# Triple-buffered projection staging tile in the mixer, with reordered rounding, weight look-ahead and sink matmul

A Trainium2 kernel in raw Bass, reviewed for correctness before it was run.

## The reference

~~~python
import jax, jax.numpy as jnp
from jax import lax
import numpy as np
D_MODEL = 1024
BATCH = 1
SEQ = 512
DEPTH = 2
CTX_LEN = 256
GRID_W = 64
HEAD_DIM = 64
A_HEADS = 6
A_KV_HEADS = 2
B_HEADS = 6
B_KV_HEADS = 2
C_GROUPS = 4
C_GROUP_DIM = 64
A_Q = A_HEADS * HEAD_DIM
A_KV = A_KV_HEADS * HEAD_DIM
B_Q = B_HEADS * HEAD_DIM
B_KV = B_KV_HEADS * HEAD_DIM
C_WIDTH = C_GROUPS * C_GROUP_DIM
MIX_WIDTH = A_Q + B_Q + C_WIDTH
D_IN = A_Q + 2 * A_KV + B_Q + 2 * B_KV + C_WIDTH
WINDOW = 128
BLOCK = 128
D_FF = 2816
ROPE_THETA = 10000.0
NORM_EPS = 1e-6
N_MOD = 9
NEG_INF = -1e30
kernel_name = "hybrid_window_axial_fourier_macaron_dit"
def rms_norm(x, g):
    xf = x.astype(jnp.float32)
    y = xf * lax.rsqrt(jnp.mean(xf * xf, axis=-1, keepdims=True) + NORM_EPS)
    return (y * g.astype(jnp.float32)).astype(x.dtype)
def modulate(x, shift, scale):
    return x * (1 + scale) + shift
def swiglu(x, w_gate, w_up, w_down):
    return (jax.nn.silu(x @ w_gate) * (x @ w_up)) @ w_down
def axial_rope_angles(length):
    t = jnp.arange(length)
    row = (t // GRID_W).astype(jnp.float32)
    col = (t % GRID_W).astype(jnp.float32)
    half = HEAD_DIM // 2
    inv = ROPE_THETA ** (-jnp.arange(0, half, 2, dtype=jnp.float32) / half)
    return row[:, None] * inv, col[:, None] * inv
def _rotate_half(x, ang):
    n2 = x.shape[-1] // 2
    cos = jnp.cos(ang)[:, None, :]
    sin = jnp.sin(ang)[:, None, :]
    x1, x2 = x[..., :n2], x[..., n2:]
    return jnp.concatenate([x1 * cos - x2 * sin, x2 * cos + x1 * sin], axis=-1)
def apply_axial_rope(x, ang_row, ang_col):
    xf = x.astype(jnp.float32)
    half = HEAD_DIM // 2
    out = jnp.concatenate([_rotate_half(xf[..., :half], ang_row),
                           _rotate_half(xf[..., half:], ang_col)], axis=-1)
    return out.astype(x.dtype)
def split_mixer_inputs(u):
    bn, length = u.shape[:2]
    sizes = (A_Q, A_KV, A_KV, B_Q, B_KV, B_KV, C_WIDTH)
    idx = [int(i) for i in np.cumsum(sizes)[:-1]]
    qa, ka, va, qb, kb, vb, uf = jnp.split(u, idx, axis=-1)
    heads = lambda t: t.reshape(bn, length, -1, HEAD_DIM)
    return heads(qa), heads(ka), heads(va), heads(qb), heads(kb), heads(vb), uf
def window_attention_latent(q, k, v, k_ctx, v_ctx, sink):
    bn, length = q.shape[:2]
    nb = length // BLOCK
    g = A_HEADS // A_KV_HEADS
    span = BLOCK + 2 * WINDOW
    scale = HEAD_DIM ** -0.5
    qb = q.reshape(bn, nb, BLOCK, A_KV_HEADS, g, HEAD_DIM)
    pad = ((0, 0), (WINDOW, WINDOW), (0, 0), (0, 0))
    kp, vp = jnp.pad(k, pad), jnp.pad(v, pad)
    def band(t):
        return jnp.concatenate(
            [t[:, s:s + length].reshape(bn, nb, BLOCK, A_KV_HEADS, HEAD_DIM) for s in (0, BLOCK, 2 * BLOCK)],
            axis=2)
    kb, vb = band(kp), band(vp)
    s_band = jnp.einsum('bnqkgd,bnskd->bnkgqs', qb, kb, preferred_element_type=jnp.float32) * scale
    s_ctx = jnp.einsum('bnqkgd,bskd->bnkgqs', qb, k_ctx, preferred_element_type=jnp.float32) * scale
    qpos = jnp.arange(nb)[:, None, None] * BLOCK + jnp.arange(BLOCK)[None, :, None]
    kpos = jnp.arange(nb)[:, None, None] * BLOCK - WINDOW + jnp.arange(span)[None, None, :]
    valid = (jnp.abs(kpos - qpos) <= WINDOW) & (kpos >= 0) & (kpos < length)
    s_band = jnp.where(valid[None, :, None, None], s_band, NEG_INF)
    sink_l = jnp.broadcast_to(sink.astype(jnp.float32).reshape(1, 1, A_KV_HEADS, g, 1, 1),
                              s_band.shape[:-1] + (1,))
    p = jax.nn.softmax(jnp.concatenate([s_band, s_ctx, sink_l], axis=-1), axis=-1)
    lc = k_ctx.shape[1]
    p_band = p[..., :span].astype(v.dtype)
    p_ctx = p[..., span:span + lc].astype(v.dtype)
    o = (jnp.einsum('bnkgqs,bnskd->bnqkgd', p_band, vb)
         + jnp.einsum('bnkgqs,bskd->bnqkgd', p_ctx, v_ctx))
    return o.reshape(bn, length, A_Q)
def global_attention_latent(q, k, v, k_ctx, v_ctx):
    bn, length = q.shape[:2]
    nb = length // BLOCK
    g = B_HEADS // B_KV_HEADS
    scale = HEAD_DIM ** -0.5
    qb = q.reshape(bn, nb, BLOCK, B_KV_HEADS, g, HEAD_DIM).transpose(1, 0, 2, 3, 4, 5)
    def one_block(qblk):
        s_lat = jnp.einsum('bqkgd,bskd->bkgqs', qblk, k, preferred_element_type=jnp.float32) * scale
        s_ctx = jnp.einsum('bqkgd,bskd->bkgqs', qblk, k_ctx, preferred_element_type=jnp.float32) * scale
        p = jax.nn.softmax(jnp.concatenate([s_lat, s_ctx], axis=-1), axis=-1).astype(v.dtype)
        return (jnp.einsum('bkgqs,bskd->bqkgd', p[..., :length], v)
                + jnp.einsum('bkgqs,bskd->bqkgd', p[..., length:], v_ctx))
    o = lax.map(one_block, qb)
    return o.transpose(1, 0, 2, 3, 4, 5).reshape(bn, length, B_Q)
def ctx_attention(q, k, v, sink=None):
    bn, lc, hq, _ = q.shape
    hk = k.shape[2]
    g = hq // hk
    qg = q.reshape(bn, lc, hk, g, HEAD_DIM)
    s = jnp.einsum('bqkgd,bskd->bkgqs', qg, k, preferred_element_type=jnp.float32) * (HEAD_DIM ** -0.5)
    if sink is not None:
        sink_l = jnp.broadcast_to(sink.astype(jnp.float32).reshape(1, hk, g, 1, 1), s.shape[:-1] + (1,))
        s = jnp.concatenate([s, sink_l], axis=-1)
    p = jax.nn.softmax(s, axis=-1)[..., :lc].astype(v.dtype)
    o = jnp.einsum('bkgqs,bskd->bqkgd', p, v)
    return o.reshape(bn, lc, hq * HEAD_DIM)
def fourier_mix(u, w_four):
    bn, length = u.shape[:2]
    ug = u.astype(jnp.float32).reshape(bn, length, C_GROUPS, C_GROUP_DIM)
    f = jnp.fft.fft2(ug, axes=(1, 3), norm='ortho').real.astype(u.dtype)
    return jnp.einsum('blgc,gcd->blgd', f, w_four).reshape(bn, length, C_WIDTH)
def trunk_layer(h, hc, c, c_ctx, p, ang_row, ang_col, update_ctx):
    mod = (jax.nn.silu(c) @ p['w_ada'] + p['b_ada'])[:, None, :]
    mod_c = jax.nn.silu(c_ctx) @ p['w_ada'] + p['b_ada']
    s1, sc1, g1, s2, sc2, g2, s3, sc3, g3 = jnp.split(mod, N_MOD, axis=-1)
    s1c, sc1c, g1c, s2c, sc2c, g2c, s3c, sc3c, g3c = jnp.split(mod_c, N_MOD, axis=-1)
    h = h + 0.5 * g1 * swiglu(modulate(rms_norm(h, p['g_ffn1']), s1, sc1), p['w1_gate'], p['w1_up'], p['w1_down'])
    hc = hc + 0.5 * g1c * swiglu(modulate(rms_norm(hc, p['g_ffn1']), s1c, sc1c), p['w1_gate'], p['w1_up'], p['w1_down'])
    qa, ka, va, qb, kb, vb, uf = split_mixer_inputs(modulate(rms_norm(h, p['g_mix']), s2, sc2) @ p['w_in'])
    qa_c, ka_c, va_c, qb_c, kb_c, vb_c, uf_c = split_mixer_inputs(
        modulate(rms_norm(hc, p['g_mix']), s2c, sc2c) @ p['w_in'])
    qb, kb = rms_norm(qb, p['g_qn']), rms_norm(kb, p['g_kn'])
    qb_c, kb_c = rms_norm(qb_c, p['g_qn']), rms_norm(kb_c, p['g_kn'])
    qa, ka = apply_axial_rope(qa, ang_row, ang_col), apply_axial_rope(ka, ang_row, ang_col)
    qb, kb = apply_axial_rope(qb, ang_row, ang_col), apply_axial_rope(kb, ang_row, ang_col)
    o = jnp.concatenate([
        window_attention_latent(qa, ka, va, ka_c, va_c, p['sink']),
        global_attention_latent(qb, kb, vb, kb_c, vb_c),
        fourier_mix(uf, p['w_four']),
    ], axis=-1) @ p['w_out']
    h = h + g2 * o
    h = h + 0.5 * g3 * swiglu(modulate(rms_norm(h, p['g_ffn2']), s3, sc3), p['w2_gate'], p['w2_up'], p['w2_down'])
    if update_ctx:
        oc = jnp.concatenate([
            ctx_attention(qa_c, ka_c, va_c, p['sink']),
            ctx_attention(qb_c, kb_c, vb_c),
            fourier_mix(uf_c, p['w_four']),
        ], axis=-1) @ p['w_out']
        hc = hc + g2c * oc
        hc = hc + 0.5 * g3c * swiglu(modulate(rms_norm(hc, p['g_ffn2']), s3c, sc3c),
                                     p['w2_gate'], p['w2_up'], p['w2_down'])
    return h, hc
def setup_inputs(seed: int = 0) -> dict:
    key = jax.random.key(seed)
    ks = jax.random.split(key, 24)
    f32 = jnp.float32
    nrm = lambda k, shape, s: jax.random.normal(k, shape, f32) * s
    gain = lambda k, shape: 1.0 + 0.02 * jax.random.normal(k, shape, f32)
    D, L = DEPTH, D_MODEL
    return {
        'x': nrm(ks[0], (BATCH, SEQ, D_MODEL), 1.0),
        'c': nrm(ks[1], (BATCH, D_MODEL), 1.0),
        'ctx': nrm(ks[2], (BATCH, CTX_LEN, D_MODEL), 1.0),
        'c_ctx': nrm(ks[3], (D_MODEL,), 1.0),
        'w_ada': nrm(ks[4], (D, L, N_MOD * L), 0.5 * L ** -0.5),
        'b_ada': nrm(ks[5], (D, N_MOD * L), 0.01),
        'g_ffn1': gain(ks[6], (D, L)),
        'g_mix': gain(ks[7], (D, L)),
        'g_ffn2': gain(ks[8], (D, L)),
        'w_in': nrm(ks[9], (D, L, D_IN), L ** -0.5),
        'g_qn': gain(ks[10], (D, HEAD_DIM)),
        'g_kn': gain(ks[11], (D, HEAD_DIM)),
        'sink': nrm(ks[12], (D, A_HEADS), 0.5),
        'w_four': nrm(ks[13], (D, C_GROUPS, C_GROUP_DIM, C_GROUP_DIM), C_GROUP_DIM ** -0.5),
        'w_out': nrm(ks[14], (D, MIX_WIDTH, L), MIX_WIDTH ** -0.5),
        'w1_gate': nrm(ks[15], (D, L, D_FF), L ** -0.5),
        'w1_up': nrm(ks[16], (D, L, D_FF), L ** -0.5),
        'w1_down': nrm(ks[17], (D, D_FF, L), D_FF ** -0.5),
        'w2_gate': nrm(ks[18], (D, L, D_FF), L ** -0.5),
        'w2_up': nrm(ks[19], (D, L, D_FF), L ** -0.5),
        'w2_down': nrm(ks[20], (D, D_FF, L), D_FF ** -0.5),
        'g_final': gain(ks[21], (L,)),
    }
def reference(x, c, ctx, c_ctx, w_ada, b_ada, g_ffn1, g_mix, g_ffn2, w_in, g_qn, g_kn, sink, w_four,
              w_out, w1_gate, w1_up, w1_down, w2_gate, w2_up, w2_down, g_final):
    length = x.shape[1]
    ang_row, ang_col = axial_rope_angles(length)
    h, hc = x, ctx
    for l in range(DEPTH):
        p = {
            'w_ada': w_ada[l], 'b_ada': b_ada[l], 'g_ffn1': g_ffn1[l], 'g_mix': g_mix[l], 'g_ffn2': g_ffn2[l],
            'w_in': w_in[l], 'g_qn': g_qn[l], 'g_kn': g_kn[l], 'sink': sink[l], 'w_four': w_four[l],
            'w_out': w_out[l], 'w1_gate': w1_gate[l], 'w1_up': w1_up[l], 'w1_down': w1_down[l],
            'w2_gate': w2_gate[l], 'w2_up': w2_up[l], 'w2_down': w2_down[l],
        }
        h, hc = trunk_layer(h, hc, c, c_ctx, p, ang_row, ang_col, update_ctx=(l < DEPTH - 1))
    return rms_norm(h, g_final)
_drawn_inputs = setup_inputs
def setup_inputs(seed=0):
    import zlib
    import numpy as np
    out = dict(_drawn_inputs(seed))
    spreads = {}
    factors = {'ctx': 2.857,
     'b_ada': 5.073,
     'g_ffn1': 8.0,
     'g_mix': 8.0,
     'g_ffn2': 8.0,
     'g_qn': 8.0,
     'g_kn': 8.0,
     'sink': 8.0,
     'g_final': 2.748}
    for name, (base, spread) in spreads.items():
        noise = np.random.default_rng([zlib.crc32(name.encode()), seed]).standard_normal(out[name].shape)
        drawn = base * np.exp(spread * noise) if base else spread * noise
        out[name] = __import__('jax').numpy.asarray(drawn.astype(out[name].dtype))
    for name, factor in factors.items():
        out[name] = (out[name] * factor).astype(out[name].dtype)
    return out
~~~

## The kernel before

This version passed the check below.

Parts that the change does not touch are left out, as marked.

~~~python
from contextlib import ExitStack
import numpy as np
import concourse.bass as bass
from concourse import mybir
F32 = mybir.dt.float32
F32R = mybir.dt.float32r
BF16 = mybir.dt.bfloat16
ALU = mybir.AluOpType
ACT = mybir.ActivationFunctionType
AX = mybir.AxisListType
P = 128
D_MODEL, SEQ, CTX, DEPTH, D_FF = 1024, 512, 256, 2, 2816
GRID_W, HD, N_MOD = 64, 64, 9
NORM_EPS, NEG_INF, ROPE_THETA = 1e-6, -1e30, 10000.0
TOK = SEQ + CTX
KD = D_MODEL // P
NF = D_FF // P
BOUNDS = (0, 5, 9, 13, 17, 22)
GROUPS = len(BOUNDS) - 1
ROOM = 5
PLAIN = 2
W_IN_TILES, W_OUT_TILES = 12, 8
PIECE = 4 * P
WHOLE_TILE = ((0, 4), (4, 8))
PIECES, RAWS, AHEAD = 5, 7, 4
SCALE = float(HD) ** -0.5
ADA_COLS = 384
FIRST_UNITS = 4
UC = ADA_COLS // P
FIRST_TILES = FIRST_UNITS * UC
EARLY = 2 * KD - FIRST_TILES
HALF = KD // 2
MODC = N_MOD * KD
MOD_TILES = DEPTH * MODC
KB, QB, KA, QA, VA, VB, UF = 0, (1, 2, 3), 4, (5, 6, 7), 8, 9, (10, 11)
ROPED = 8
P_RING, LAG = 4, 3
# ... lines 38 to 43 left out
X_STEPS = 2 * KD
# ... lines 45 to 154 left out
def build(nc, x_t, ctx_t, c_cols, c_rows, w_first, w_turned, b_ada, gains, g_final, qk_gain, sink, w_in, w_four, w_out,
# ... lines 156 to 159 left out
    with ctx:
        sem_of = {}
        def sem(name):
            sem_of[name] = ctx.enter_context(nc.semaphore(name))
# ... lines 164 to 227 left out
        sq_lat = sb("sq_lat", [P, 2, SEQ], F32, work + 57344)
        ada_junk_first = sb("ada_junk_first", [P, 2, D_MODEL], BF16, work + 61440)
        ada_junk = sb("ada_junk", [P, 2, D_MODEL], BF16, work + 75776)
        ada_rows = sb("ada_rows", [2, 2, ADA_COLS], F32, work + 83968)
        sq_ctx = sb("sq_ctx", [P, KD, CTX], F32, work)
        v2 = sb("v2", [P, 2, 6, 2 * P], F32R, work)
        qkh = sb("qkh", [P, 2, TOK], F32R, work + 12288)
        qkl = sb("qkl", [P, 2, TOK], F32R, work + 18432)
        roped = sb("roped", [P, 2, TOK], F32, work + 24576)
        rot = sb("rot", [P, 2, SEQ], F32, work + 30720)
        ucos = sb("ucos", [P, 2, SEQ], F32, work + 34816)
        rope_tab = sb("rope_tab", [P, 2, SEQ], F32, work + 38912)
        un = sb("un", [P, 2, TOK], F32, work + 43008)
        uf = sb("uf", [P, 2, TOK], F32, work + 49152)
        pos_lat = sb("pos_lat", [P, 4, SEQ + 1], F32, work + 55296)
        pos_ctx = sb("pos_ctx", [P, 2, CTX + 1], F32, work + 63520)
        fsum = sb("fsum", [P, 2, TOK], F32, work + 65600)
        fodd = sb("fodd", [P, 2, TOK // 2], F32, work + 71744)
        v1 = sb("v1", [P, 6, 2, 2 * P], F32, work + 75776)
        four = sb("four", [P, 2, 2 * P], F32, work + 88064)
        wf = sb("wf", [P, 2, P], F32, work + 90112)
        k2 = sb("k2", [P, 2, 2, TOK], F32R, work + 12288)
        q2 = sb("q2", [P, 2, 3, TOK], F32R, work + 24576)
        prob = sb("prob", [P, P_RING, TOK], F32, work + 43008)
        pth = sb("pth", [P, 2, 6, 3 * P], F32R, work + 55296)
# ... lines 253 to 255 left out
        scratch = nc.dram_tensor("qk_parts", [8, 2, P, TOK], F32).ap()
        ring = [ctx.enter_context(nc.psum_tensor(f"ring{i}", [P, 1024], F32)) for i in range(2)]
        row = ctx.enter_context(nc.psum_tensor("row", [P, 2048], F32))
# ... lines 259 to 305 left out
        CONSTS = 11
# ... lines 307 to 314 left out
        FFN_INDEX = {s["n"]: i for i, s in enumerate([s for s in stages if s["kind"] != "mix"])}
# ... lines 316 to 359 left out
        def _(sp):
# ... lines 361 to 403 left out
            for s in stages:
                layer, n = s["layer"], s["n"]
                if s["kind"] == "mix":
                    r0 = s["raw0"]
                    load_w(r0, 8)
                    sp.wait_ge(x_ready, X_STEPS * (n + 1))
                    sp.dma_start(rope_tab[:], rope).then_inc(tab_loaded, 16)
                    sp.wait_ge(wf_zeroed, layer + 1)
                    for g in range(4):
# ... lines 413 to 452 left out
                for unit in s["units"]:
# ... lines 454 to 457 left out
                    if unit == (3,) and n in plan.first_ada:
# ... lines 459 to 461 left out
                        load_ada(plan.first_ada[n] + 1)
            sp.wait_ge(stored[0], 32 * 4 * DEPTH)
            sp.wait_ge(stored[1], 32 * 4 * DEPTH)
            for p, (a, b, _, _) in enumerate(halves(SEQ)):
                for d in range(KD):
# ... lines 467 to 469 left out
        def pool_ffn(pool, s, sum_squares):
            n = s["n"]
            loaded = lambda r: pool.wait_ge(w_loaded[r % RAWS], 16 * (r // RAWS + 1))
            def sums(i):
                a11, a21, a22, a12 = range(s["raw_of"][i], s["raw_of"][i] + 4)
# ... lines 475 to 508 left out
        def _(pool):
            pool.memset(ones[:], 1.0).then_inc(consts_ready, 1)
            pool.memset(head_sel[:], 0.0).then_inc(consts_ready, 1)
            pool.memset(ident[:], 0.0).then_inc(consts_ready, 1)
            pool.memset(ident_b[:], 0.0).then_inc(consts_ready, 1)
            pool.memset(band_mask[:], 0.0).then_inc(consts_ready, 1)
# ... lines 515 to 545 left out
            for s in stages:
                layer, n, ow = s["layer"], s["n"], s["out_width"]
                if s["kind"] == "mix":
                    pool.wait_ge(x_ready, X_STEPS * (n + 1))
                    pool.memset(wf[:], 0.0).then_inc(wf_zeroed, 1)
                    pool.wait_ge(tab_loaded, 16 * (layer + 1))
                    for q in range(8):
                        g, sl, width = 8 * layer + q, q % 2, w_in_width(layer, q)
                        pool.wait_ge(rot_done, g + 1)
                        if q >= 2:
                            pool.wait_ge(qlo_done, g - 1)
                        if width == TOK:
                            pool.tensor_copy(roped[:, sl, SEQ:TOK], un[:, sl, SEQ:TOK])
                        pool.tensor_tensor(rot[:, sl], rot[:, sl], rope_tab[:, 1], ALU.mult).then_inc(rope_done, 1)
                        pool.wait_ge(rope_done, 2 * g + 1)
                        pool.tensor_tensor(roped[:, sl, 0:SEQ], rot[:, sl], ucos[:, sl], ALU.add).then_inc(rope_done, 1)
                    def split_out(k, issued):
                        pool.wait_ge(scaled_pool, (s["scores"] + issued) // 3 * 2 + max(0, issued % 3 - 1))
                        b, kv, q, g = s["tiles"][3 * k]
                        tr = s["scores"] // 3 + k
                        here, cols = slice(kv * HD, kv * HD + HD), slice(q * P, (q + 1) * P)
                        pool.wait_ge(osum_done, tr + 1)
                        o = osum[here, k % 2].rearrange("p (g q) -> p g q", q=P)
                        pool.tensor_copy(xh[here, 3 * b:3 * b + 3, cols], o).then_inc(ohi_done, 1)
                        pool.wait_ge(ohi_done, tr + 1)
# ... lines 571 to 574 left out
                    for i, (b, kv, q, g) in enumerate(s["tiles"]):
# ... lines 576 to 580 left out
                        pool.tensor_scalar(prob[:, i % P_RING, lo:TOK], prob[:, i % P_RING, lo:TOK], row_inv[:, i % 8:i % 8 + 1], None,
                                           ALU.mult).then_inc(scaled_pool, 1)
                        if g == 2 and i >= 11:
                            split_out(i // 3 - 3, i + 1)
# ... lines 585 to 591 left out
        def act_w_in(act, s, split_hi):
            layer = s["layer"]
            e0, q0 = W_IN_TILES * layer, 8 * layer
            act.preload_act_table(ACT.Sqrt)
            def round_qk(q):
                width = w_in_width(layer, q)
                act.wait_ge(rope_done, 2 * (q0 + q) + 2)
                if q0 + q >= 2:
                    act.wait_ge(stored[q % 2], 32 * ((q0 + q) // 2))
                act.activation(qkh[:, q % 2, 0:width], roped[:, q % 2, 0:width], ACT.Copy).then_inc(qhi_done, 1)
            def head_std(j):
                n_ = 2 * w_in_width(layer, j) // P
                act.wait_ge(bn_done, 4 * layer + j - KB + 1)
                if 4 * layer + j - KB >= 1:
                    act.wait_ge(brstd_done, 4 * layer + j - KB)
                act.activation(head_rms[:, 0:n_], side[:, 0:n_], ACT.Sqrt, bias=eps[:], scale=1.0 / HD).then_inc(bstd_done, 1)
            def round_values(b):
                for half, (a, n_) in enumerate(((0, 4), (4, 2))):
                    act.wait_ge(v_turned, 4 * layer + 2 * b + half + 1)
                    for kv, col in ((0, 0), (1, 3 * HD)):
                        last = act.activation(v2[:, b, a:a + n_, col:col + HD],
                                              bank[half][:, 0:n_ * P].rearrange("p (n f) -> p n f", f=P)[:, :, kv * HD:kv * HD + HD], ACT.Copy)
                    last.then_inc(vhi_done, 1)
            for j in range(W_IN_TILES):
                width = w_in_width(layer, j)
                if j > 0:
                    split_hi(s["tile"][j + 1], 2)
                if j == 6:
                    act.wait_ge(four_mm, layer + 1)
                    act.activation(four[:].rearrange("p c n -> p (c n)"), bank[0][:, 0:4 * P], ACT.Copy).then_inc(four_ready, 1)
                if j == UF[1]:
                    round_values(0)
                act.wait_ge(piece_used, s["tile"][j] + 2)
                if j in UF:
                    act.activation(uf[:, j % 2, 0:width], ring[j % 2][:, 0:width], ACT.Copy).then_inc(evac_done, 1)
                else:
                    if j >= 2:
                        act.wait_ge(rope_done, 2 * (q0 + j - 2) + 2)
                    last = act.activation(un[:, j % 2, 0:width], ring[j % 2][:, 0:width], ACT.Copy, scale=SCALE if j in QA else 1.0)
                    if j not in (KB,) + QB:
                        last.then_inc(evac_done, 1)
                    else:
                        if j > KB:
                            head_std(j - 1)
                        act.activation(acc[:, 0:width], ring[j % 2][:, 0:width], ACT.Square).then_inc(evac_done, 1)
                    if j == QB[2] + 1:
                        head_std(QB[2])
                        act.preload_act_table(ACT.Exp)
                if 0 <= j - 2 < ROPED:
                    round_qk(j - 2)
            round_values(1)
        def act_fourier(act, layer, between):
            for blk in (0, 2, 4):
                act.wait_ge(f1_done, 6 * layer + blk + 1)
                act.activation(v1[:, blk].rearrange("p c n -> p (c n)"), bank[0][:, 0:4 * P], ACT.Copy).then_inc(v1_even, 1)
            for c in range(2):
                wd = w_in_width(layer, UF[0])
                odd, wo = fourier_banks(c)[1], (SEQ + CTX) // 2 if wd == TOK else SEQ // 2
                if c == 0:
                    between()
                act.wait_ge(f2_done, 2 * layer + c + 1)
                act.activation(fodd[:, c, 0:wo], odd[:, 0:wo], ACT.Copy).then_inc(fodd_done, 1)
                if c == 0:
                    round_fourier(act, layer, 0)
        def round_fourier(act, layer, c):
            wd = w_in_width(layer, UF[0])
            act.wait_ge(fsum_done, 2 * layer + c + 1)
            act.activation(xh[:, 6 + c, 0:wd], fsum[:, c, 0:wd], ACT.Copy).then_inc(fhi_done, 1)
        def act_ffn(act, s, split_hi, add_shift, widen_rows, square_after):
            n, layer, width, p0 = s["n"], s["layer"], s["width"], s["pairs"]
# ... lines 662 to 664 left out
            round_late = rounds_late(s)
            def ahead(q):
                if q + AHEAD < end:
                    split_hi(q + AHEAD)
# ... lines 669 to 672 left out
            def round_product(i):
                act.wait_ge(prod_done, p0 + i + 1)
                act.activation(act_hi[:, at_of(i), 0:width], c1[:, 0:width], ACT.Copy).then_inc(ahi_done, 1)
            def round_turned(x):
                parts = t_parts(s)
                for p, (t1, c, a, b) in enumerate(parts):
# ... lines 679 to 686 left out
                    if x != 2:
                        act.activation(dst, src, ACT.Copy).then_inc(thi_done, 1)
                    else:
                        act.wait_ge(step_ready, FFN_INDEX[n] + 1)
# ... lines 691 to 696 left out
                add_shift(n, width, 1, k, shift)
            plain_silu(0)
            for j in range(1, 4):
                ahead(q + j)
            round_product(0)
            q = s["pair"][1]
            ahead(q)
            round_turned(0)
            ahead(q + 1)
            round_turned(1)
            plain_silu(1)
            ahead(q + 2)
            round_turned(2)
            ahead(q + 3)
            open_pair = 1
            for unit in s["units"][PLAIN:]:
                if len(unit) == 2:
                    g, d = unit
                    if (g, d) == (GROUPS - 1, 0):
                        act.preload_act_table(ACT.Sqrt)
                    for e in range(len(plan.parts(g))):
                        ahead(s["down"][unit] + e)
                    if open_pair is not None:
                        round_product(open_pair)
                        open_pair = None
                    if g == GROUPS - 1:
# ... lines 723 to 729 left out
                if k > 0:
                    act.wait_ge(comb_done, 3 * k)
                act.activation(m1[:, 0:w2], a_bank, ACT.Copy).then_inc(copy_done, 1)
                if open_pair is not None and not round_late:
                    round_product(open_pair)
                ahead(q + 1)
                act.wait_ge(piece_used, q + 2)
                act.activation(m5[:, 0:w2], c_bank, ACT.Copy).then_inc(copy_done, 1)
                ahead(q + 2)
                act.wait_ge(piece_used, q + 3)
                act.activation(u2[:, 0:w2], a_bank, ACT.Copy).then_inc(copy_done, 1)
                if open_pair is not None and round_late:
                    round_product(open_pair)
# ... lines 743 to 754 left out
        def _(act):
            def split_hi(first, count=1):
                for q in range(first, first + count):
# ... lines 758 to 769 left out
                    src = raw[:, r % RAWS] if r is not None else (s_one if sums % 4 == 1 else s_two)[:]
                    act.activation(weights(q, 0, cols)[0], src[:, 0:cols], ACT.Copy).then_inc(whi_ready, 1)
            def square(s, d, p, a, b):
                if d >= 2:
                    act.wait_ge(acc_done, sum_count(s, d - 2, p))
                act.activation(sq[:, d % 2, a:b], h[:, d, a:b], ACT.Square).then_inc(sq_done, 1)
            def std(n, width, p):
                a, b, o, _ = halves(width)[p]
                act.wait_ge(ssq_ready, 2 * n + p + 1)
                act.activation(rms[:, a // P:b // P], side[:, o:o + (b - a) // P], ACT.Sqrt, bias=eps[:],
                               scale=1.0 / D_MODEL).then_inc(std_done, 1)
            def widen(n, width):
                a, b, _, _ = halves(width)[1]
# ... lines 783 to 847 left out
            def read_row(u):
                act.wait_ge(ada_row_mm, u + 1)
                if u >= 2:
                    act.wait_ge(first_turned, u - 1)
                act.activation(ada_rows[:, u % 2], ring[0][0:2, u % 2 * SEQ:u % 2 * SEQ + ADA_COLS], ACT.Copy).then_inc(ada_row_read, 1)
            read_row(0)
            read_row(1)
# ... lines 855 to 877 left out
            for s in stages:
                layer, n, width, ow = s["layer"], s["n"], s["width"], s["out_width"]
                if s["kind"] == "mix":
                    act_w_in(act, s, split_hi)
                    tiles = s["tiles"]
                    for i in range(len(tiles) + LAG + 6):
# ... lines 884 to 888 left out
                        if 0 <= j < len(tiles):
# ... lines 890 to 898 left out
                            act.activation(pth[:, j // 3 % 2, 0:nb, g * P:(g + 1) * P],
                                           row[:, c0:c0 + nb * P].rearrange("p (n q) -> p n q", q=P), ACT.Copy).then_inc(pth_done, 1)
                        k = i - LAG - 5
                        if k >= 0 and k % 3 == 0 and k // 3 < len(tiles) // 3:
# ... lines 903 to 905 left out
                            act.wait_ge(pv_done, tr + 1)
                            act.activation(corr[here, k // 3 % 2], bank[0][there, 0:3 * P], ACT.Copy).then_inc(corr_done, 1)
                        if i < len(tiles):
                            b, kv, q, g = tiles[i]
# ... lines 910 to 932 left out
                    norm(n + 1, SEQ, None, None, s)
        def dve_w_in(dve, s, split_lo):
            layer = s["layer"]
            e0, q0 = W_IN_TILES * layer, 8 * layer
            def head_norm_rope(j):
                sl, width = j % 2, w_in_width(layer, j)
                if j < KA:
                    b = 4 * layer + j - KB
                    kq = 2 * layer + (1 if j == KB else 0)
                    if b == 0:
                        dve.wait_ge(qkg_ready, 1)
                    dve.wait_ge(head_spread, b + 1)
                    dve.scalar_tensor_tensor(out=un[:, sl, 0:width], in0=un[:, sl, 0:width], scalar=qkg[:, kq:kq + 1],
                                             in1=side[:, 0:width], op0=ALU.mult, op1=ALU.mult).then_inc(unorm_done, 1)
                    dve.wait_ge(unorm_done, b + 1)
                dve.wait_ge(evac_done, e0 + j + 1)
                if j == 0:
                    dve.wait_ge(tab_loaded, 16 * (layer + 1))
                dve.stream_shuffle(rot[:, sl], un[:, sl, 0:SEQ], [i ^ 16 for i in range(32)])
                dve.tensor_tensor(ucos[:, sl], un[:, sl, 0:SEQ], rope_tab[:, 0], ALU.mult).then_inc(rot_done, 1)
            def head_reciprocal(j):
                b, n_ = 4 * layer + j - KB, 2 * w_in_width(layer, j) // P
                dve.wait_ge(bstd_done, b + 1)
                dve.reciprocal(head_inv[:, 0:n_], head_rms[:, 0:n_]).then_inc(brstd_done, 1)
                dve.wait_ge(brstd_done, b + 1)
                if b >= 1:
                    dve.wait_ge(head_spread, b)
                dve.tensor_copy(rstd[:, 0:n_ * HD].rearrange("p (n f) -> p n f", f=HD),
                                head_inv[:, 0:n_].rearrange("p (n o) -> p n o", o=1).broadcast_to([P, n_, HD])).then_inc(bwide_done, 1)
            def rest_qk(q):
                width = w_in_width(layer, q)
                dve.wait_ge(qhi_done, q0 + q + 1)
                dve.tensor_tensor(qkl[:, q % 2, 0:width], roped[:, q % 2, 0:width], qkh[:, q % 2, 0:width].bitcast(F32),
                                  ALU.subtract).then_inc(qlo_done, 1)
# ... lines 967 to 987 left out
        def dve_fourier(dve, layer, between):
            for blk in (1, 3, 5):
                dve.wait_ge(f1_done, 6 * layer + blk + 1)
                dve.tensor_copy(v1[:, blk].rearrange("p c n -> p (c n)"), bank[1][:, 0:4 * P]).then_inc(v1_odd, 1)
            between()
            for c in range(2):
# ... lines 994 to 1008 left out
        def dve_attention(dve, s, split_lo):
            layer, tiles = s["layer"], s["tiles"]
            for i in range(len(tiles) + LAG + 6):
# ... lines 1012 to 1015 left out
                if i < len(tiles):
# ... lines 1017 to 1020 left out
                    dve.reduce_max(neg_max[:, i % 4:i % 4 + 1], ring[i % 2][:, lo:TOK], AX.X,
                                   negate=True).then_inc(nm_ready, 1)
                j = i - 1
                if 0 <= j < len(tiles):
# ... lines 1025 to 1030 left out
                    if g == 0:
                        dve.wait_ge(inv_ready, sj + 1)
                        lo = SEQ - P * len(key_blocks(b, q))
                        dve.tensor_scalar(prob[:, j % P_RING, lo:TOK], prob[:, j % P_RING, lo:TOK], row_inv[:, j % 8:j % 8 + 1], None,
                                          ALU.mult).then_inc(scaled_dve, 1)
                j = i - LAG
                if 0 <= j < len(tiles):
# ... lines 1038 to 1043 left out
                    dve.tensor_tensor(ptl[:, j // 3 % 2, 0:nb, part], row[:, c0:c0 + nb * P].rearrange("p (n q) -> p n q", q=P),
                                      pth[:, j // 3 % 2, 0:nb, part].bitcast(F32), ALU.subtract).then_inc(pt_ready, 1)
                k = i - LAG - 5
                if k >= 0 and k % 3 == 0 and k // 3 < len(tiles) // 3:
# ... lines 1048 to 1055 left out
        def dve_ffn(dve, s, split_lo, ada_slot, ada_slot_end, ada_bias, one_gate, residual, early_residual):
# ... lines 1057 to 1061 left out
            in_blocks = lambda a: a.rearrange("p (b q) -> p b q", q=P)
            def ahead(q):
                if q + AHEAD < end:
                    split_lo(q + AHEAD)
# ... lines 1066 to 1070 left out
            def product_rest(i):
                dve.wait_ge(silu_done, p0 + i + 1)
                if i < PLAIN:
                    dve.wait_ge(piece_used, s["pair"][i] + 4)
                    dve.tensor_tensor(c1[:, 0:width], c1[:, 0:width], ring[1][:, 0:width], ALU.mult).then_inc(prod_done, 1)
                else:
                    dve.wait_ge(piece_used, s["pair"][i] + 7)
                    dve.tensor_tensor(c1_even, c1_even, in_blocks(pair_banks(i, w2)[0]), ALU.mult).then_inc(prod_done, 1)
            def rest_product(i):
                dve.wait_ge(ahi_done, p0 + i + 1)
# ... lines 1081 to 1096 left out
            def rest_turned(x):
                parts = t_parts(s)
                for p, (t1, c, a, b) in enumerate(parts):
# ... lines 1100 to 1106 left out
                    if x != 2:
                        dve.tensor_tensor(lo, src, hi.bitcast(F32), ALU.subtract).then_inc(tlo_done, 1)
                        continue
                    for k in range(HALF):
# ... lines 1111 to 1116 left out
            product_rest(0)
            q = s["pair"][1]
            turned_sum(0)
            turned_sum(1)
            rest_product(0)
            ahead(q)
            turned_sum(2)
            rest_turned(0)
            ahead(q + 1)
            rest_turned(1)
            ahead(q + 2)
            product_rest(1)
            rest_turned(2)
            ahead(q + 3)
            open_pair = 1
            for unit in s["units"][PLAIN:]:
                if len(unit) == 2:
                    g, d = unit
                    if open_pair is not None:
                        product_rest(open_pair)
                    for e in range(len(plan.parts(g))):
                        ahead(s["down"][unit] + e)
                    if open_pair is not None:
                        rest_product(open_pair)
                        open_pair = None
                    ada_slot((n, *unit))
# ... lines 1143 to 1191 left out
        def _(dve):
# ... lines 1193 to 1199 left out
            def ada_columns(i, tile, rows, junk):
                for c, done in ((0, ada_lat_done), (1, ada_ctx_done)):
                    if i > FIRST_TILES:
                        dve.wait_ge(done, i - FIRST_TILES)
                    dve.scalar_tensor_tensor(out=junk[:, c], in0=tile, scalar=1.0, in1=rows[:, c], op0=ALU.mult,
                                             op1=ALU.mult, accum_out=modv[:, c, i:i + 1]).then_inc(done, 1)
            def ada_bias(a, b):
                dve.wait_ge(ada_lat_done, b - FIRST_TILES)
# ... lines 1208 to 1227 left out
            def one_gate(n, layer, stage, d):
# ... lines 1229 to 1231 left out
                dve.tensor_scalar(vec_gate[:, :, d], modv[:, :, col], bias_ada[:, col:col + 1], 1.0 if stage == 1 else 0.5,
                                  ALU.add, ALU.mult).then_inc(gate_ready, 1)
            def invert(n, width, p):
                a, b, _, _ = halves(width)[p]
                dve.wait_ge(std_done, 2 * n + p + 1)
                dve.reciprocal(rms_inv[:, a // P:b // P], rms[:, a // P:b // P]).then_inc(inv_done, 1)
            def norm(n, width, layer, stage, before=None):
                late = list(range(before["whole"], KD)) if before is not None else []
                if layer is not None:
# ... lines 1241 to 1246 left out
                    for c in range(2):
                        dve.scalar_tensor_tensor(out=vec_scale[:, c], in0=modv[:, c, col + KD:col + 2 * KD], scalar=1.0,
                                                 in1=gain[:, 3 * layer + stage], op0=ALU.add, op1=ALU.mult).then_inc(vec_ready, 1)
                    if stage != 1:
                        dve.tensor_scalar(shift_step[:], modv[:, :, col:col + HALF], -1.0, None, ALU.mult).then_inc(step_ready, 1)
                    dve.wait_ge(vec_ready, 2 * (n + 1))
                if before is not None:
# ... lines 1254 to 1264 left out
                if layer is None:
                    for p, (a, b, o, _) in enumerate(halves(width)):
# ... lines 1267 to 1269 left out
                        for d in range(KD):
                            dve.scalar_tensor_tensor(out=h[:, d, a:b], in0=h[:, d, a:b], scalar=gain_final[:, d:d + 1],
                                                     in1=side[:, o:o + b - a], op0=ALU.mult, op1=ALU.mult).then_inc(out_ready, 1)
                            if late and d % 2 == 1:
                                late_residual(before, late.pop(0))
                    return
                for p, (a, b, o, c) in enumerate(halves(width)):
                    base = X_STEPS * n + KD * p
                    dve.wait_ge(rstd_spread[p], n + 1)
                    for d in range(KD + 1):
# ... lines 1280 to 1283 left out
                        if d < KD:
                            t1 = t1_lat[:, d, a:b] if b <= SEQ else t1_ctx[:, d]
                            dve.scalar_tensor_tensor(out=t1, in0=h[:, d, a:b], scalar=vec_scale[:, c, d:d + 1],
                                                     in1=side[:, o:o + b - a], op0=ALU.mult, op1=ALU.mult).then_inc(t1_ready, 1)
                        if d >= 1:
                            e = d - 1
# ... lines 1290 to 1302 left out
            def early_residual(s, d):
                a, b, o, c = halves(s["out_width"])[0]
                dve.wait_ge(part_done, s["parts"] + d - s["whole"] + 1)
                dve.scalar_tensor_tensor(out=h[:, d, a:b], in0=ring[out_ring(s, d)][:, o:o + b - a], scalar=vec_gate[:, c, d:d + 1],
                                         in1=h[:, d, a:b], op0=ALU.mult, op1=ALU.add).then_inc(part_resid, 1)
            def late_residual(before, d):
                width = before["out_width"]
                a, b, o, c = halves(width)[1]
                dve.wait_ge(piece_used, out_done(before, d))
                dve.scalar_tensor_tensor(out=h[:, d, a:b], in0=ring[out_ring(before, d)][:, o:o + b - a], scalar=vec_gate[:, c, d:d + 1],
                                         in1=h[:, d, a:b], op0=ALU.mult, op1=ALU.add).then_inc(resid_done, 1)
            def sum_first(d):
                dve.wait_ge(sq_first[0], d + 1)
# ... lines 1316 to 1353 left out
                    continue
                dve_ffn(dve, s, split_lo, ada_slot, ada_slot_end, ada_bias, one_gate, residual, early_residual)
                if n + 1 < len(stages):
                    nx = stages[n + 1]
                    norm(n + 1, nx["width"], nx["layer"], 1 if nx["kind"] == "mix" else 0, s)
                else:
                    norm(n + 1, SEQ, None, None, s)
        def pe_mixer(pe, s, product, product_pair, last_products):
            layer, n, tiles = s["layer"], s["n"], s["tiles"]
            x_w = w_in_width(layer, UF[0])
            blocks = 6 if x_w == TOK else 4
            e0 = W_IN_TILES * layer
            def head_squares(j):
                b, width = 4 * layer + j - KB, w_in_width(layer, j)
                pe.wait_ge(evac_done, e0 + j + 1)
                if j > KB:
                    pe.wait_ge(unorm_done, b)
                for m in range(width // P):
                    last = pe.matmul(side[:, 2 * m:2 * m + 2], acc[:, m * P:(m + 1) * P], head_sel[:], start=True, stop=True)
                last.then_inc(bn_done, 1)
            def spread_head(j):
                b, width = 4 * layer + j - KB, w_in_width(layer, j)
                pe.wait_ge(bwide_done, b + 1)
                for m in range(width // P):
                    last = pe.transpose(side[:, m * P:(m + 1) * P], rstd[:, m * P:(m + 1) * P], ident[:])
                last.then_inc(head_spread, 1)
            def turn_values(b):
                pe.wait_ge(evac_done, e0 + VA + b + 1)
                for half, (a, n_) in enumerate(((0, 4), (4, 2))):
                    if b == 1:
                        pe.wait_ge(v_ready, 4 * layer + half + 1)
                    elif half == 0:
                        pe.wait_ge(four_ready, layer + 1)
                    for m in range(n_):
                        last = pe.transpose(bank[half][:, m * P:(m + 1) * P], un[:, b, (a + m) * P:(a + m + 1) * P], ident[:])
                    last.then_inc(v_turned, 1)
            def fourier():
                for blk in range(6):
                    if blk < 2:
                        pe.wait_ge(v_ready, 4 * layer + 3 + blk)
                    elif blk % 2 == 0:
                        pe.wait_ge(v1_even, 3 * layer + blk // 2)
                    else:
                        pe.wait_ge(v1_odd, 3 * layer + blk // 2)
                    src = blk if blk < blocks else 0
                    for c in range(2):
                        last = pe.matmul(bank[blk % 2][:, c * 2 * P:(c + 1) * 2 * P], uf[:, c, src * P:(src + 1) * P], four[:, c],
# ... lines 1401 to 1409 left out
                        for m in range(nb):
                            pe.matmul(even[:, e0:e0 + hn + 1], v1[:, b0 + m, c, 0:P], tab[:, m, 0:hn + 1], start=(m == 0), stop=(m == nb - 1))
                        for m in range(nb):
                            last = pe.matmul(odd[:, o0:o0 + hn], v1[:, b0 + m, c, P:2 * P], tab[:, m, hn + 1:n_ + 1], start=(m == 0), stop=(m == nb - 1))
                    last.then_inc(f2_done, 1)
            for j in range(W_IN_TILES):
                if j > 1:
                    slot_free(pe, s, j)
                if j == 0:
                    product_pair(s, s["tile"][0], TOK)
                elif j > 1:
                    product(ring[j % 2], s["tile"][j], WHOLE_TILE, xh, xl, w_in_width(layer, j),
                            k_wait=lambda k: spread_head(j - 2) if k == KD // 2 and j - 2 <= QB[2] else None)
                if j == 5:
                    pe.wait_ge(wf_loaded, 64 * (layer + 1))
                    pe.wait_ge(more_loaded, 16 * 5)
                    for c in range(2):
                        for part in range(2):
                            o = (2 * c + part) * P
                            last = pe.matmul(bank[0][:, o:o + P], chan[:, part], wf[:, c], start=True, stop=True)
                    last.then_inc(four_mm, 1)
                if 0 <= j - 1 <= QB[2]:
                    head_squares(j - 1)
                if j == UF[0]:
                    turn_values(0)
# ... lines 1435 to 1437 left out
            def scores(i):
# ... lines 1439 to 1448 left out
                    k0 = keys[0] * P
                    edges = []
                    if b == 0:
                        if keys[0] == q - 1:
                            edges.append((0, lo))
                        if keys[-1] == q + 1:
                            edges.append((1, SEQ - P))
                    for part in range(2):
                        pe.matmul(out[:, lo:SEQ], query, k2[:, z % 2, part, k0:k0 + SEQ - lo], start=(part == 0),
                                  stop=(part == 1 and not edges))
                    for m, (e, col) in enumerate(edges):
                        pe.matmul(out[:, col:col + P], ident_b[:], band_mask[:, e], start=False, stop=(m == len(edges) - 1))
                if b == 0:
                    sc = 6 * layer + 3 * kv + g
                    pe.matmul(out[:, lo - 1:lo], ident[:], sinks[:, sc:sc + 1], start=True, stop=True)
                for part in range(2):
                    last = pe.matmul(out[:, SEQ:TOK], query, k2[:, z % 2, part, SEQ:TOK], start=(part == 0), stop=(part == 1))
                last.then_inc(sc_done, 1)
            def turn_probs(i):
                b, kv, q, g = tiles[i]
                si = s["scores"] + i
                nb = len(key_blocks(b, q)) + 2
                lo, c0 = TOK - nb * P, turned_from(i, nb)
                pe.wait_ge(*scaled(si))
                if i >= 2:
                    pe.wait_ge(pt_ready, si - 1)
                else:
                    pe.wait_ge(fsum_done, 2 * layer + 2)
                shared = [m for m in range(nb) if SEQ <= c0 + m * P < 2 * SEQ]
# ... lines 1478 to 1481 left out
                last.then_inc(p_turned, 1)
            def weigh_values(k, part):
                b, kv, q, g = tiles[3 * k]
                tr = s["scores"] // 3 + k
# ... lines 1486 to 1536 left out
        def pe_ffn(pe, s, product, part_product, product_pair, last_products):
# ... lines 1538 to 1540 left out
            of_t = lambda y, x, k: y[:, x, k, 0:w2].rearrange("p (b q) -> p b q", q=P)
            def block_product(bank, q, moving, start):
                pe.wait_ge(wlo_ready, q + 1)
                out = bank.rearrange("p (b q) -> p b q", q=P)
# ... lines 1545 to 1629 left out
        def _(pe):
            def product(out, q, parts, xs_hi, xs_lo, width, k_wait=None):
                for j, (k0, k1) in enumerate(parts):
                    pe.wait_ge(wlo_ready, q + j + 1)
# ... lines 1634 to 1784 left out
def kernel(**inputs):
# ... lines 1786 to 1794 left out
    arrays = {
# ... lines 1796 to 1804 left out
        "qk_gain": c(np.tile(np.stack([a["g_qn"], a["g_kn"]], 1).reshape(DEPTH * 2, HD), (1, 2)).T),
# ... lines 1806 to 1814 left out
    args = {k: nc.dram_tensor(k, v.shape, mybir.dt.from_np(v.dtype), kind="ExternalInput").ap() for k, v in arrays.items()}
    out = nc.dram_tensor("out", (P, KD, SEQ), F32, kind="ExternalOutput").ap()
# ... lines 1817 to 1820 left out
~~~

## The change

The mixer's input-projection tiles were evacuated into a two-slot `un` buffer, so ScalarE had to wait for RoPE of tile `j - 2` before copying tile `j` out of PSUM. The change gives `un` three slots, with the third in space at the start of `work`, so that reusing a slot waits only for RoPE of tile `j - 3`. An explicit wait on VectorE then protects `rot` and `ucos`. It also moves the last two `round_qk` calls, one FFN weight look-ahead, the head-spread point in the last layer and the sink matmul, to shorten stalls.

~~~diff
--- before.py
+++ after.py
@@ -236,9 +236,9 @@
         roped = sb("roped", [P, 2, TOK], F32, work + 24576)
         rot = sb("rot", [P, 2, SEQ], F32, work + 30720)
         ucos = sb("ucos", [P, 2, SEQ], F32, work + 34816)
         rope_tab = sb("rope_tab", [P, 2, SEQ], F32, work + 38912)
-        un = sb("un", [P, 2, TOK], F32, work + 43008)
+        un = [sb(f"un{i}", [P, TOK], F32, at_un) for i, at_un in enumerate((work + 43008, work + 46080, work))]
         uf = sb("uf", [P, 2, TOK], F32, work + 49152)
         pos_lat = sb("pos_lat", [P, 4, SEQ + 1], F32, work + 55296)
         pos_ctx = sb("pos_ctx", [P, 2, CTX + 1], F32, work + 63520)
         fsum = sb("fsum", [P, 2, TOK], F32, work + 65600)
@@ -554,9 +554,9 @@
                         pool.wait_ge(rot_done, g + 1)
                         if q >= 2:
                             pool.wait_ge(qlo_done, g - 1)
                         if width == TOK:
-                            pool.tensor_copy(roped[:, sl, SEQ:TOK], un[:, sl, SEQ:TOK])
+                            pool.tensor_copy(roped[:, sl, SEQ:TOK], un[q % 3][:, SEQ:TOK])
                         pool.tensor_tensor(rot[:, sl], rot[:, sl], rope_tab[:, 1], ALU.mult).then_inc(rope_done, 1)
                         pool.wait_ge(rope_done, 2 * g + 1)
                         pool.tensor_tensor(roped[:, sl, 0:SEQ], rot[:, sl], ucos[:, sl], ALU.add).then_inc(rope_done, 1)
                     def split_out(k, issued):
@@ -620,15 +620,17 @@
                     act.wait_ge(four_mm, layer + 1)
                     act.activation(four[:].rearrange("p c n -> p (c n)"), bank[0][:, 0:4 * P], ACT.Copy).then_inc(four_ready, 1)
                 if j == UF[1]:
                     round_values(0)
+                if j - 2 in (ROPED - 2, ROPED - 1):
+                    round_qk(j - 2)
                 act.wait_ge(piece_used, s["tile"][j] + 2)
                 if j in UF:
                     act.activation(uf[:, j % 2, 0:width], ring[j % 2][:, 0:width], ACT.Copy).then_inc(evac_done, 1)
                 else:
-                    if j >= 2:
-                        act.wait_ge(rope_done, 2 * (q0 + j - 2) + 2)
-                    last = act.activation(un[:, j % 2, 0:width], ring[j % 2][:, 0:width], ACT.Copy, scale=SCALE if j in QA else 1.0)
+                    if j >= 3:
+                        act.wait_ge(rope_done, 2 * (q0 + j - 3) + 2)
+                    last = act.activation(un[j % 3][:, 0:width], ring[j % 2][:, 0:width], ACT.Copy, scale=SCALE if j in QA else 1.0)
                     if j not in (KB,) + QB:
                         last.then_inc(evac_done, 1)
                     else:
                         if j > KB:
@@ -636,9 +638,9 @@
                         act.activation(acc[:, 0:width], ring[j % 2][:, 0:width], ACT.Square).then_inc(evac_done, 1)
                     if j == QB[2] + 1:
                         head_std(QB[2])
                         act.preload_act_table(ACT.Exp)
-                if 0 <= j - 2 < ROPED:
+                if 0 <= j - 2 < ROPED - 2:
                     round_qk(j - 2)
             round_values(1)
         def act_fourier(act, layer, between):
             for blk in (0, 2, 4):
@@ -705,10 +707,10 @@
             ahead(q + 1)
             round_turned(1)
             plain_silu(1)
             ahead(q + 2)
+            ahead(q + 3)
             round_turned(2)
-            ahead(q + 3)
             open_pair = 1
             for unit in s["units"][PLAIN:]:
                 if len(unit) == 2:
                     g, d = unit
@@ -941,16 +943,18 @@
                     kq = 2 * layer + (1 if j == KB else 0)
                     if b == 0:
                         dve.wait_ge(qkg_ready, 1)
                     dve.wait_ge(head_spread, b + 1)
-                    dve.scalar_tensor_tensor(out=un[:, sl, 0:width], in0=un[:, sl, 0:width], scalar=qkg[:, kq:kq + 1],
+                    dve.scalar_tensor_tensor(out=un[j % 3][:, 0:width], in0=un[j % 3][:, 0:width], scalar=qkg[:, kq:kq + 1],
                                              in1=side[:, 0:width], op0=ALU.mult, op1=ALU.mult).then_inc(unorm_done, 1)
                     dve.wait_ge(unorm_done, b + 1)
                 dve.wait_ge(evac_done, e0 + j + 1)
                 if j == 0:
                     dve.wait_ge(tab_loaded, 16 * (layer + 1))
-                dve.stream_shuffle(rot[:, sl], un[:, sl, 0:SEQ], [i ^ 16 for i in range(32)])
-                dve.tensor_tensor(ucos[:, sl], un[:, sl, 0:SEQ], rope_tab[:, 0], ALU.mult).then_inc(rot_done, 1)
+                if q0 + j >= 2:
+                    dve.wait_ge(rope_done, 2 * (q0 + j - 2) + 2)
+                dve.stream_shuffle(rot[:, sl], un[j % 3][:, 0:SEQ], [i ^ 16 for i in range(32)])
+                dve.tensor_tensor(ucos[:, sl], un[j % 3][:, 0:SEQ], rope_tab[:, 0], ALU.mult).then_inc(rot_done, 1)
             def head_reciprocal(j):
                 b, n_ = 4 * layer + j - KB, 2 * w_in_width(layer, j) // P
                 dve.wait_ge(bstd_done, b + 1)
                 dve.reciprocal(head_inv[:, 0:n_], head_rms[:, 0:n_]).then_inc(brstd_done, 1)
@@ -1125,10 +1129,10 @@
             ahead(q + 1)
             rest_turned(1)
             ahead(q + 2)
             product_rest(1)
+            ahead(q + 3)
             rest_turned(2)
-            ahead(q + 3)
             open_pair = 1
             for unit in s["units"][PLAIN:]:
                 if len(unit) == 2:
                     g, d = unit
@@ -1362,8 +1366,10 @@
             layer, n, tiles = s["layer"], s["n"], s["tiles"]
             x_w = w_in_width(layer, UF[0])
             blocks = 6 if x_w == TOK else 4
             e0 = W_IN_TILES * layer
+            def spread_at(layer):
+                return KD // 2 if layer < DEPTH - 1 else KD - 2
             def head_squares(j):
                 b, width = 4 * layer + j - KB, w_in_width(layer, j)
                 pe.wait_ge(evac_done, e0 + j + 1)
                 if j > KB:
@@ -1384,9 +1390,9 @@
                         pe.wait_ge(v_ready, 4 * layer + half + 1)
                     elif half == 0:
                         pe.wait_ge(four_ready, layer + 1)
                     for m in range(n_):
-                        last = pe.transpose(bank[half][:, m * P:(m + 1) * P], un[:, b, (a + m) * P:(a + m + 1) * P], ident[:])
+                        last = pe.transpose(bank[half][:, m * P:(m + 1) * P], un[(VA + b) % 3][:, (a + m) * P:(a + m + 1) * P], ident[:])
                     last.then_inc(v_turned, 1)
             def fourier():
                 for blk in range(6):
                     if blk < 2:
@@ -1418,9 +1424,9 @@
                 if j == 0:
                     product_pair(s, s["tile"][0], TOK)
                 elif j > 1:
                     product(ring[j % 2], s["tile"][j], WHOLE_TILE, xh, xl, w_in_width(layer, j),
-                            k_wait=lambda k: spread_head(j - 2) if k == KD // 2 and j - 2 <= QB[2] else None)
+                            k_wait=lambda k: spread_head(j - 2) if k == spread_at(layer) and j - 2 <= QB[2] else None)
                 if j == 5:
                     pe.wait_ge(wf_loaded, 64 * (layer + 1))
                     pe.wait_ge(more_loaded, 16 * 5)
                     for c in range(2):
@@ -1457,13 +1463,13 @@
                         pe.matmul(out[:, lo:SEQ], query, k2[:, z % 2, part, k0:k0 + SEQ - lo], start=(part == 0),
                                   stop=(part == 1 and not edges))
                     for m, (e, col) in enumerate(edges):
                         pe.matmul(out[:, col:col + P], ident_b[:], band_mask[:, e], start=False, stop=(m == len(edges) - 1))
+                for part in range(2):
+                    last = pe.matmul(out[:, SEQ:TOK], query, k2[:, z % 2, part, SEQ:TOK], start=(part == 0), stop=(part == 1))
                 if b == 0:
                     sc = 6 * layer + 3 * kv + g
-                    pe.matmul(out[:, lo - 1:lo], ident[:], sinks[:, sc:sc + 1], start=True, stop=True)
-                for part in range(2):
-                    last = pe.matmul(out[:, SEQ:TOK], query, k2[:, z % 2, part, SEQ:TOK], start=(part == 0), stop=(part == 1))
+                    last = pe.matmul(out[:, lo - 1:lo], ident[:], sinks[:, sc:sc + 1], start=True, stop=True)
                 last.then_inc(sc_done, 1)
             def turn_probs(i):
                 b, kv, q, g = tiles[i]
                 si = s["scores"] + i
~~~

## The check

The check is the build for the chip, then a run in the instruction-level simulator with its race detector on. The run must end, and the outputs must be finite and agree with the reference within bounds. The ways it can end:

A. it passes
B. a data race: two accesses to the same memory (SBUF, PSUM or DRAM) that nothing orders, a PSUM bank conflict among them
C. a semaphore race: a wait that different increments can meet, or an increment or clear that is not ordered with a wait and can change what the wait sees
D. deadlock or hang: instructions wait on each other for ever, whether the build finds the cycle, the simulator stops, or the run times out
E. NaN or inf turns up in an output or on the way
F. wrong values: finite, but they differ from the reference by more than the check allows
G. a read of memory that was never written or still holds another tile's data, or an access out of bounds
H. the build refuses the kernel: no space, an operand or instruction that the hardware rules do not allow, or a check of the builder such as low-precision accumulation
I. the chip stops the program with an error

## The review, before the run

**Third `un` slot against `v2` (least trusted).**
- The new slot is `un2` at `work`: 768 fp32, bytes 0 to 3071 of each partition.
- `v2 = sb("v2", [P, 2, 6, 2 * P], F32R, work)` starts at the same byte. `v2[:, 0, m]` covers bytes 1024m to 1024m+1023, so `v2[:, 0, 0:3]` lies exactly on `un2`.
- `VA` is 8 and 8 % 3 = 2, so the window-attention values sit in `un2`. `turn_values(0)` on PE reads them through `un[(VA + b) % 3]`.
- Half 0 transposes columns 0:512 and increments `v_turned`. Half 1 transposes columns 512:768 and increments it again.
- ScalarE in `round_values(0)` waits `4 * layer + 2 * b + half + 1`. For half 0 that is `4 * layer + 1`, which is only PE's first increment.
- It then writes `v2[:, 0, 0:4, 0:64]` and `[..., 192:256]`. For block 2 these are elements 512:576 and 704:768 of `un2`, which PE's half-1 transposes still read.

The old `un` at `work + 43008` did not touch `v2`, so the per-half wait was sufficient there.

**Whether another wait orders the pair.**
- PE runs `turn_values(0)` after the product of tile 10.
- ScalarE's last visible `piece_used` wait before `round_values(0)` is `s["tile"][10] + 2`, which is met when tile 10 is used, before the transposes.
- The body of `split_hi(s["tile"][12], 2)` is not shown. With five piece slots it should need only about `tile[11] - 1` pieces used, which is again earlier than the transposes.
- `four_ready` runs from ScalarE to PE, the wrong direction.
- The Trainium skill, "Trainium Architecture — The Big Picture", says engines run in parallel and synchronize only through semaphores. ScalarE's write and PE's read are therefore unordered.
- If the write wins, context values in V are corrupted. The detector should report the pair before any output comparison.

**Other uses of `un`.**
- Tile `j` reuses the slot of `j - 3`. The wait `2 * (q0 + j - 3) + 2` covers VectorE's shuffle and multiply (`rot_done`, then Pool) and Pool's context copy. Tiles 8 and 9 wait for RoPE 5 and 6. Safe.
- `sq_ctx` also starts at `work`, but it belongs to a norm that finishes before these products. `un2` is first written at `j = 2`, after `piece_used`. Safe.
- `VB` goes to `un[0]`, which `prob` reuses later, behind `sc_done` and PE order. `round_values(1)` writes from byte 6144 on. Safe.

**`rot` and `ucos`.** The removed indirect guard is replaced by `dve.wait_ge(rope_done, 2 * (q0 + j - 2) + 2)`. The old path already required that RoPE before `evac_done`, so no cycle is added. Pool gives two increments per tile, so the counts agree.

**`round_qk(6)` and `round_qk(7)` before evacuations 8 and 9.** The old code already waited for the same RoPE there. The `stored` wait concerns tiles 4 and 5, which need neither evacuation 8 nor 9. Each of the eight calls still happens once. No deadlock found.

**Spread point.** `KD - 2` lies in the second weight part, as `KD // 2` did, so the `wlo_ready` dependency is unchanged and the call still happens once per tile.

**FFN look-ahead.** Piece `q + 7` in five slots needs piece `q + 2`, in pair 1. PE can use that piece without `round_turned(2)`. ScalarE and VectorE move the call consistently.

**Sink matmul.** It writes column `lo - 1` in the first bank after the band group ends; the context scores use the second bank. The Trainium skill's "PSUM — Partial Sum Buffer" page says a group's first matmul clears bits and not data, so the finished band scores survive. `sc_done` moves to the true last matmul.

**Build and numerics.** Shapes, dtypes and operand starts remain legal, and no arithmetic formula changes.

Chances: A 8%, B 84%, C 1%, D 2%, E 1%, F 3%, G 0.5%, H 0.4%, I 0.1%.

Forecast: B

## The result

The version failed with a data race.

~~~text
RaceCondition: Single-core race (core 0)
WRITE(v2_109) without proper synchronization with prior op READ(un2_118) which is PE instruction #3593, but this WRITE is only synchronized with PE instructions through #3592.
Prior Instruction I-19471 :  PE Matmult out=[dt.float32@row_set+1024:[[2048, 128], [1, 128]]] in=[dt.float32@ident_57_set:[[128, 128], [1, 128]], dt.float32@un2_118_set+512:[[768, 128], [1, 128]]] start_tensor_calc=True stop_tensor_calc=True is_transpose=True tile_size=(128, 128) tile_position=(0, 0) 
Current Instruction I-4895 : ACT Activation wait:S[v_turned]>=1 out=[dt.float32r@v2_109_set:[[3072, 128], [256, 4], [1, 64]]] in=[dt.float32@row_set+1536:[[2048, 128], [128, 4], [1, 64]], 0, 1, 0] func=ActivationFunctionType.Copy 
~~~

## The repair

A later version passed the same check. Against the failing version:

~~~diff
--- before.py
+++ after.py
@@ -231,19 +231,19 @@
         ada_rows = sb("ada_rows", [2, 2, ADA_COLS], F32, work + 83968)
         sq_ctx = sb("sq_ctx", [P, KD, CTX], F32, work)
         v2 = sb("v2", [P, 2, 6, 2 * P], F32R, work)
         qkh = sb("qkh", [P, 2, TOK], F32R, work + 12288)
         qkl = sb("qkl", [P, 2, TOK], F32R, work + 18432)
         roped = sb("roped", [P, 2, TOK], F32, work + 24576)
         rot = sb("rot", [P, 2, SEQ], F32, work + 30720)
         ucos = sb("ucos", [P, 2, SEQ], F32, work + 34816)
         rope_tab = sb("rope_tab", [P, 2, SEQ], F32, work + 38912)
-        un = [sb(f"un{i}", [P, TOK], F32, at_un) for i, at_un in enumerate((work + 43008, work + 46080, work))]
+        un = [sb(f"un{i}", [P, TOK], F32, at_un) for i, at_un in enumerate((work + 43008, work + 46080, work + 6144))]
         uf = sb("uf", [P, 2, TOK], F32, work + 49152)
         pos_lat = sb("pos_lat", [P, 4, SEQ + 1], F32, work + 55296)
         pos_ctx = sb("pos_ctx", [P, 2, CTX + 1], F32, work + 63520)
         fsum = sb("fsum", [P, 2, TOK], F32, work + 65600)
         fodd = sb("fodd", [P, 2, TOK // 2], F32, work + 71744)
         v1 = sb("v1", [P, 6, 2, 2 * P], F32, work + 75776)
         four = sb("four", [P, 2, 2 * P], F32, work + 88064)
         wf = sb("wf", [P, 2, P], F32, work + 90112)
         k2 = sb("k2", [P, 2, 2, TOK], F32R, work + 12288)
~~~

## Why

**The cause.** The change puts the third `un` slot at `work`: `enumerate((work + 43008, work + 46080, work))`. The buffer `v2` starts at the same byte. One slot is 768 fp32, and `v2[:, 0, m]` is 256 elements, so `un2` lies exactly on `v2[:, 0, 0:3]`.

`VA` is 8 and 8 % 3 is 2, so the window-attention values are evacuated into `un2`. Those values are then turned into `v2[:, 0]`, so the transpose's source and its rounded destination share bytes.

**The order of events.**
1. `turn_values(0)` on PE transposes `un2` in two halves. Half 0 reads columns 0:512 and half 1 reads columns 512:768. Each half ends with one increment of `v_turned`.
2. `round_values(0)` on ScalarE waits `4 * layer + 2 * b + half + 1` before each half.
3. In layer 0 with `b` 0 and `half` 0 this is 1, the `S[v_turned]>=1` of the message. It is met by PE's first increment, at the end of half 0.
4. ScalarE then writes `v2[:, b, a:a + n_, col:col + HD]`. For `kv` 0 these are elements 0:64, 256:320, 512:576 and 768:832.
5. PE's half 1 starts with a read of columns 512:640 of `un2`. Elements 512:576 are in both accesses.

**The tool's message.** The prior read is `un2_118_set+512`, which is `a + m` = 4: the first transpose of half 1. The write has pattern `[256, 4], [1, 64]` at offset 0 of `v2`, which is the `kv` 0 activation. The write is synchronized through PE #3592, which fits half 0's last transpose carrying the increment. The read is the next instruction, #3593.

The arithmetic gives another clash that the tool did not reach. The `kv` 1 activation also writes 704:768, which half 1's second transpose reads.

In the earlier version `un` was at `work + 43008`, clear of `v2`, so a wait per half was enough.

**The repair.** Its one changed line moves the slot to `work + 6144`. `v2[:, 0]` ends at byte 6143, so `un2` now lies on `v2[:, 1, 0:3]`. ScalarE writes there in `round_values(1)`, whose first wait is `4 * layer + 3`.

PE reaches that count only after both halves of `turn_values(0)` and the first half of `turn_values(1)`. By then every read of `un2` in this layer is over. `turn_values(1)` itself reads `un[0]`, since 9 % 3 is 0, and that slot is not in `v2`.

This is a cure: the bytes are still shared, but an existing wait now orders ScalarE's writes behind the reads. The version with it passed the same check.

The repair leaves the moved `round_qk` calls, the look-aheads, `spread_at`, the `rope_done` wait on VectorE and the sink matmul as they were. They had no part in the fault.

Another possible cure would keep the slot at `work` and make the first wait of `round_values(0)` cover both halves (not run). VectorE's use of `v2` stands in lines left out, so whether that alone would be enough is not settled.

The tool lists the read as the prior op; the evidence does not settle which access would come first on a chip, nor whether the outputs would have differed.

## On a chip

Yes, it could do harm: the Trainium skill's "Trainium Architecture — The Big Picture" calls unsynchronized concurrent access to the same memory a real hazard, and in the code nothing shown holds ScalarE back until half 1 has read `un2`. If the write comes first, PE transposes overwritten context columns and window attention gets wrong values; if PE comes first, this pair does no harm. Which happens is a matter of timing, and no chip run is shown.

## The review in hindsight

The review was right in both letter and place. The deciding step was to lay the new slot over `v2` byte by byte and then hold the wait against PE's halves: "For half 0 that is `4 * layer + 1`, which is only PE's first increment." It named elements 512:576, the overlap of the two instructions that the tool reported.

It also closed the way out by asking whether `piece_used` or `four_ready` could order the pair. Its figure for the body of `split_hi`, which is left out, was an estimate, and it was marked as one. The result bears out the conclusion drawn from it, though not the figure itself, since the tool found ordering only through #3592.

The remark that `round_values(1)` writes "from byte 6144 on" names the address that the repair uses. The moved calls that it judged safe all remained in the version that passed. No real flaw is found in it.

## What to carry to other kernels

When a buffer moves onto the bytes of another, list every reader and writer of both, and work out the overlap in elements. A wait that was enough for data passing through PSUM need not be enough once source and destination share bytes. Where a producer signals in parts, check that the count waited for covers the last read of the shared bytes and not only the part being consumed. Here moving the buffer to a region written after a later signal was the whole cure; the readers and writers of a new region need the same check.
